# A change to a kernel

A Trainium2 kernel in raw Bass. Each change is traced through the code before it is run; then its result is given, and at the end why.

## The inputs

From the reference program:

~~~python
D_MODEL = 1024
BATCH = 1
SEQ = 512
DEPTH = 1
DEC_BATCH = 8
DEC_SEQ = 4
PAST_LEN = 4096
PAGE_SIZE = 128
SB_HEADS = 8
SB_HEAD_DIM = 64
SB_WIDTH = SB_HEADS * SB_HEAD_DIM
Q_BLOCK = 128
SB_BIAS_START = -2.0
RET_HEADS = 4
RET_QK_DIM = 128
RET_V_DIM = 256
RET_QK_WIDTH = RET_HEADS * RET_QK_DIM
RET_V_WIDTH = RET_HEADS * RET_V_DIM
RET_CHUNK = 128
ROPE_BASE = 10000.0
PEER_HEADS = 8
PEER_HALF = 128
PEER_QUERY_DIM = 2 * PEER_HALF
N_KEYS = 128
N_EXPERTS = N_KEYS * N_KEYS
PEER_TOPK = 16
PLE_DIM = 256
RMS_EPS = 1e-6
PROJ_SIZES = (SB_WIDTH, SB_WIDTH, SB_WIDTH, RET_QK_WIDTH, RET_QK_WIDTH, RET_V_WIDTH, RET_V_WIDTH, D_MODEL, D_MODEL)
PROJ_SPLITS = tuple(int(s) for s in np.cumsum(PROJ_SIZES)[:-1])
PROJ_WIDTH = int(sum(PROJ_SIZES))
kernel_name = "stickbreak_retention_peer_hybrid_step"
F32 = jnp.float32
~~~

The reference program's inputs, by name, type and shape:

~~~text
x_prompt: float32 [1, 512, 1024]
x_sample: float32 [8, 4, 1024]
cache_k: float32 [1, 320, 128, 8, 64]
cache_v: float32 [1, 320, 128, 8, 64]
state_ret: float32 [1, 8, 4, 128, 256]
page_table: int32 [8, 32]
p_prompt: float32 [1, 1, 512, 256]
p_sample: float32 [1, 8, 4, 256]
norm_mix_g: float32 [1, 1024]
w_in: float32 [1, 1024, 6656]
q_norm_g: float32 [1, 64]
k_norm_g: float32 [1, 64]
sb_bias: float32 [1, 8]
ret_norm_g: float32 [1, 4, 256]
w_a_up: float32 [1, 512, 1024]
w_b_up: float32 [1, 1024, 1024]
w_out: float32 [1, 1024, 1024]
norm_ffn_g: float32 [1, 1024]
peer_w_q: float32 [1, 1024, 2048]
peer_sub_keys: float32 [1, 8, 2, 128, 128]
peer_u: float32 [1, 16384, 1024]
peer_v: float32 [1, 16384, 1024]
norm_ple_g: float32 [1, 1024]
w_ple_gate: float32 [1, 1024, 1024]
w_ple: float32 [1, 256, 1024]
~~~

## The kernel

This version passes the check below. Parts that the changes do not touch are left out, as marked.

~~~python
from contextlib import ExitStack
import concourse.bass as bass
from concourse import mybir
F32 = mybir.dt.float32
I32 = mybir.dt.int32
U32 = mybir.dt.uint32
ALU = mybir.AluOpType
ACT = mybir.ActivationFunctionType
AX = mybir.AxisListType
P = 128
D = 1024
DC = D // P
SEQ = 512
PT = SEQ // P
DECB, DECT = 8, 4
NS = DECB * DECT
TILES = PT + 1
TOK = SEQ + NS
H, HD = 8, 64
HP = H // 2
RH, RK, RV = 4, 128, 256
PAGES = 32
PEER_H, TOPK, NKEY = 8, 16, 128
# ... lines 24 to 83 left out
    half = RK // 2
# ... lines 85 to 92 left out
W_AT = 5120
W_SIZE = DC * 512
W_BUFS = 3
HT_AT = W_AT + W_BUFS * W_SIZE
OAT_AT = HT_AT + DC * TOK
R = OAT_AT + HP * TOK
ARENA = R + 28800
def bass_decoder_step(nc, ins, outs, consts):
    ctx = ExitStack()
    with ctx:
        arena = ctx.enter_context(nc.sbuf_tensor("arena", [P, ARENA], F32))
        ps = ctx.enter_context(nc.psum_tensor("ps", [P, 8, 512], F32))
        def sem(name):
            return ctx.enter_context(nc.semaphore(name))
        def mem(at, *shape, parts=P, first=0):
            n = 1
            for k in shape:
                n *= k
            v = arena[first:first + parts, at:at + n]
            if len(shape) == 1:
                return v
            names = "abcd"[:len(shape)]
            pattern = "p (" + " ".join(names) + ") -> p " + " ".join(names)
            return v.rearrange(pattern, **dict(zip(names, shape)))
        def const(name, *shape):
            at, n = CONST_AT[name]
            return mem(at, *(shape or (n,)))
        def bcast(ap, *shape):
            return ap.to_broadcast([*shape])
        ident = const("ident")
# ... lines 123 to 132 left out
        bias_col = mem(param(1), 1)
        stat = mem(param(64), 64)
        stat2 = mem(param(64), 64)
        table = ctx.enter_context(nc.sbuf_tensor("table", [1, DECB * PAGES], I32))
# ... lines 137 to 158 left out
        def load_weights(sp, upto):
            while next_load[0] < min(upto, len(order)):
# ... lines 161 to 166 left out
                dst = mem(W_AT + (k % W_BUFS) * W_SIZE, c, n)
# ... lines 168 to 214 left out
        def transposed_to(dve, dst, uses, gain=None):
# ... lines 216 to 225 left out
        def mean_square_root(act, dve_link, ready, squares, junk, src, done, n):
            for t in range(TILES):
# ... lines 228 to 231 left out
                act.activation(stat2[0:rows(t), t:t + 1], stat[0:rows(t), t:t + 1], ACT.Sqrt,
                               bias=const("eps")[0:rows(t), :], scale=1.0 / D).then_inc(done, 1)
# ... lines 234 to 238 left out
        with nc.Block() as block:
# ... lines 240 to 259 left out
            def _(act):
                act.wait_ge(consts_in, 16)
                mean_square_root(act, None, x_in, sq0, mem(HT_AT, D), lambda t: X0[:, t, :], root0, lambda t: 16 * (t + 1))
            @block.vector
            def _(dve):
                link = chained(dve, dve_chain)
                for t in range(TILES):
                    n = rows(t)
                    dve.wait_ge(root0, t + 1)
                    link(dve.reciprocal(stat[0:n, 8 + t:9 + t], stat2[0:n, t:t + 1]))
                    dve.tensor_scalar(XN0[0:n, t, :], X0[0:n, t, :], stat[0:n, 8 + t:9 + t], None,
                                      ALU.mult).then_inc(xn0, 1)
                dve.wait_ge(small_in, 16 * 10)
                dve.wait_ge(root0, TILES)
                transposed_to(dve, hT, uses, mix_gain)
            @block.tensor
            def _(pe):
                pe.wait_ge(consts_in, 16)
                transposes(pe, lambda t: XN0[:, t, :], uses, xn0, lambda t: t + 1)
# ... lines 279 to 281 left out
        SAMPLE_AT = R + 28000
        QTs = mem(SAMPLE_AT, HP, NS)
        KTs = mem(SAMPLE_AT + HP * NS, HP, NS)
        Vs = mem(SAMPLE_AT + 2 * HP * NS, 512)
# ... lines 286 to 288 left out
        s1_sq, s1_sum, s1_root, s1_tok = (sem("s1_" + n) for n in ("squares", "sums", "roots", "tokens"))
        kst = [sem(f"k_stored{n}") for n in range(3)]
        def project(pe, w, t, use, x=hT, nd=DC):
# ... lines 292 to 301 left out
        with nc.Block() as block:
            @block.sync
            def _(sp):
                for n in range(NQK):
                    c, t = groups[n]
                    if c == 1:
                        sp.wait_ge(s1_tok, n + 1)
                        dst = outs["k_prompt"][0, 0, cols(t)] if t < PT else outs["k_sample"][0].rearrange("b t h d -> (b t) h d")
                        sp.dma_start(dst.rearrange("n h d -> n (h d)"), QK[0:rows(t), n % 3, :]).then_inc(kst[n % 3], 16)
                for t in range(TILES):
                    b, before = proj[NQK + t]
                    sp.wait_ge(bank_free[b], before + 1)
                    dst = outs["v_prompt"][0, 0, cols(t)] if t < PT else outs["v_sample"][0].rearrange("b t h d -> (b t) h d")
# ... lines 315 to 334 left out
            def _(act):
                def evacuate(n):
                    c, t = groups[n]
                    bank = reader_waits(act, turn[n])
                    full = (QT, KT)[c][:, :, cols(t)] if t < PT else (QTs, KTs)[c]
                    freed(act.activation(full, bank.rearrange("p (c n) -> p c n", c=4)[:, :, 0:rows(t)],
                                         ACT.Copy, scale=(HD ** -0.5 if c == 0 else 1.0)), turn[n])
                for n, (c, t) in enumerate(groups):
                    r = rows(t)
                    bank = reader_waits(act, proj[n])
                    if c < 2:
# ... lines 346 to 349 left out
                        act.activation(stat2[0:r, (n % 2) * 8:(n % 2) * 8 + 8], stat[0:r, (n % 2) * 8:(n % 2) * 8 + 8], ACT.Sqrt,
                                       bias=const("eps")[0:r, :], scale=1.0 / HD).then_inc(s1_root, 1)
                    else:
                        freed(act.activation(V[:, t, :] if t < PT else Vs[0:NS, :], bank[0:r, :], ACT.Copy), proj[n])
# ... lines 354 to 356 left out
            def _(dve):
                link = chained(dve, dve_chain)
                for n in range(NQK):
# ... lines 360 to 365 left out
                    dve.tensor_reduce(stat[0:r, so:so + 8], SQ[0:r, n % 2, :].rearrange("p (h d) -> p h d", h=H), AX.X,
                                      ALU.add).then_inc(s1_sum, 1)
                    bank = reader_waits(dve, proj[n])
                    g = qk_gain[0:r, c:c + 1, :].to_broadcast([r, H, HD])
                    qg = QG[0:r, n % 2, :].rearrange("p (h d) -> p h d", h=H)
                    freed(dve.tensor_tensor(qg, bank[0:r, :].rearrange("p (h d) -> p h d", h=H), g, ALU.mult), proj[n])
                    dve.wait_ge(s1_root, n + 1)
                    link(dve.reciprocal(stat[0:r, 16 + so:24 + so], stat2[0:r, so:so + 8]))
                    dve.wait_ge(bank_free[proj[n][0]], proj[n][1] + 1)
                    if n >= 3:
                        dve.wait_ge(bank_full[turn[n - 3][0]], turn[n - 3][1] + 1)
                        if groups[n - 3][0] == 1:
# ... lines 378 to 383 stand in the diff
        Z2 = mem(R + 17152, 2, ZW)
        E2 = mem(R + 19712, 2, ZW)
        SP2 = mem(R + 22272, 2, ZW)
        A2 = mem(R + 24832, 2, ZW)
        z_put, e_abs, e_exp, e_ln, sp_put, arg_put, a_put = (
            sem("pa_" + n) for n in ("z", "abs", "exp", "ln", "softplus", "arg", "weights"))
        score = {(h, j): take(j) for h in range(H) for j in range(PT)}
        suffix = {}
        for h in range(H):
            for j in range(PT - 1, -1, -1):
# ... lines 394 to 399 stand in the diff
                    lo = 64 * (h % 2)
                    for j in range(PT):
                        bank = pe_claims(pe, score[h, j])
                        filled(pe.matmul(bank[:, 0:WID[j]], KT[lo:lo + 64, h // 2, cols(j)],
                                         QT[lo:lo + 64, h // 2, j * P:], start=True, stop=True), score[h, j])
                def suffixes(h):
                    pe.wait_ge(sp_put, h + 1)
                    for j in range(PT - 1, -1, -1):
                        bank = pe_claims(pe, suffix[h, j])
                        last = pe.matmul(bank[:, 0:WID[j]], const("tri"), SP2[:, h % 2, OFF[j]:OFF[j] + WID[j]],
                                         start=True, stop=(j == PT - 1))
                        for k in range(j + 1, PT):
                            last = pe.matmul(bank[:, (k - j) * P:WID[j]], const("ones")[:, 0:P],
                                             SP2[:, h % 2, OFF[k]:OFF[k] + WID[k]], start=False, stop=(k == PT - 1))
                        filled(last, suffix[h, j])
                def outputs(h):
                    lo = 64 * (h % 2)
                    bank = pe_claims(pe, attn_out[h])
                    pe.wait_ge(a_put, h + 1)
# ... lines 419 to 422 left out
                scores(0)
                for h in range(H):
                    if h + 1 < H:
                        scores(h + 1)
# ... lines 427 to 431 left out
            def _(dve):
                link = chained(dve, dve_chain)
                def logits(h):
                    if h >= 2:
                        dve.wait_ge(arg_put, h - 1)
                    for j in range(PT):
                        bank = reader_waits(dve, score[h, j])
                        z = Z2[:, h % 2, OFF[j]:OFF[j] + WID[j]]
                        first = dve.scalar_tensor_tensor(out=z[:, 0:P], in0=bank[:, 0:P], scalar=bias_row[:, h:h + 1],
                                                         in1=const("diag_mask"), op0=ALU.add, op1=ALU.min)
# ... lines 442 to 449 left out
                    dve.sem_inc(z_put, 1)
                def softplus(h):
                    dve.wait_ge(e_ln, h + 1)
                    dve.scalar_tensor_tensor(out=SP2[:, h % 2, :], in0=Z2[:, h % 2, :], scalar=0.0, in1=E2[:, h % 2, :],
                                             op0=ALU.max, op1=ALU.add).then_inc(sp_put, 1)
                def arguments(h):
                    for j in range(PT - 1, -1, -1):
                        bank = reader_waits(dve, suffix[h, j])
                        z = Z2[:, h % 2, OFF[j]:OFF[j] + WID[j]]
                        freed(dve.tensor_tensor(z, z, bank[:, 0:WID[j]], ALU.subtract), suffix[h, j])
                    for j in range(PT):
                        dve.wait_ge(bank_free[suffix[h, j][0]], suffix[h, j][1] + 1)
                    dve.sem_inc(arg_put, 1)
                logits(0)
                for h in range(H):
                    if h + 1 < H:
                        if h >= 1:
                            dve.wait_ge(a_put, h)
                        logits(h + 1)
# ... lines 469 to 471 left out
            def _(act):
                act.preload_act_table_set("natural_log_exp_and_others")
                def softplus_parts(h):
                    act.wait_ge(z_put, h + 1)
                    if h >= 2:
                        act.wait_ge(sp_put, h - 1)
                    e = E2[:, h % 2, :]
                    act.activation(e, Z2[:, h % 2, :], ACT.Abs).then_inc(e_abs, 1)
                    act.wait_ge(e_abs, h + 1)
                    act.activation(e, e, ACT.Exp, scale=-1.0).then_inc(e_exp, 1)
                    act.wait_ge(e_exp, h + 1)
                    act.activation(e, e, ACT.Ln, bias=1.0).then_inc(e_ln, 1)
                def weights(h):
                    act.wait_ge(arg_put, h + 1)
                    if h >= 2:
                        act.wait_ge(bank_full[7], attn_out[h - 2][1] + 1)
                    act.activation(A2[:, h % 2, :], Z2[:, h % 2, :], ACT.Exp).then_inc(a_put, 1)
                def keep(h):
                    lo = 64 * (h % 2)
                    bank = reader_waits(act, attn_out[h])
                    freed(act.activation(oaT[lo:lo + 64, h // 2, 0:SEQ], bank[lo:lo + 64, :], ACT.Copy), attn_out[h])
                softplus_parts(0)
                for h in range(H):
                    weights(h)
                    if h + 1 < H:
                        softplus_parts(h + 1)
# ... lines 498 to 504 stand in the diff
        AdT = mem(R + 22528, 4, P)
        Od = mem(R + 23040, 512)
# ... lines 507 to 514 stand in the diff
            sem("d_" + n) for n in ("zn_full", "z_free", "z_put", "ln_put", "softplus_put", "act_step"))
        scanned, new_total, total_put, carry_full, carry_put, arg_put = (
            sem("d_" + n) for n in ("scanned", "new_total", "total_put", "carry_full", "carry_put", "argument_put"))
        a_put, a_turned, a_kept, values_used = (
            sem("d_" + n) for n in ("weights_put", "weights_turned", "weights_kept", "values_used"))
        an_put, an_turned, an_kept, o_copied, o_turned, o_kept, q_zero = (
            sem("d_" + n) for n in ("new_weights_put", "new_weights_turned", "new_weights_kept", "o_copied",
                                    "o_turned", "o_kept", "q_zero"))
# ... lines 523 to 651 stand in the diff
                dve.memset(qb_flat, 0.0).then_inc(q_zero, 1)
                for g in range(1, 4):
                    for buf in (An, AnT, Vs):
                        dve.memset(buf[32 * g:32 * g + 32, :], 0.0).then_inc(q_zero, 1)
                dve.wait_ge(q_zero, 10)
# ... lines 657 to 667 stand in the diff
                                             op1=ALU.min).then_inc(z_put, 1)
                    dve.wait_ge(ln_put, b * 3 + 1)
                    dve.scalar_tensor_tensor(out=En[0:NS, :], in0=Zn[0:NS, :], scalar=0.0, in1=En[0:NS, :],
                                             op0=ALU.max, op1=ALU.add).then_inc(sp_put, 1)
                    dve.wait_ge(sp_put, b * 3 + 1)
                    dve.tensor_tensor_scan(Cn[0:NS, ::-1], const("ones")[0:NS, 0:NS], En[0:NS, ::-1], 0.0,
                                           ALU.mult, ALU.add).then_inc(scanned, 1)
                    dve.wait_ge(scanned, b * 3 + 1)
# ... lines 676 to 706 stand in the diff
        VB = mem(R + 6912, TILES, D)
        RAW = mem(R + 17152, 2, 512)
        RC = mem(R + 18176, 2, 512)
        RS = mem(R + 19200, 2, 512)
        QR = mem(R + 20224, 3, 512)
        raw_put, cos_put, sin_put, rot_put = (sem("rope_" + n) for n in ("raw", "cos", "sin", "out"))
        groups = [(c, t) for c in range(4) for t in range(TILES)]
# ... lines 714 to 721 left out
        with nc.Block() as block:
            @block.sync
            def _(sp):
                load_weights(sp, load_no["vb1"] + 4)
            @block.tensor
            def _(pe):
                def turn_back(n):
# ... lines 729 to 731 left out
                    for h in range(RH):
                        last = pe.transpose(bank[:, h * P:h * P + rows(t)], rotated(n)[0:rows(t), h * P:(h + 1) * P],
                                            ident[0:rows(t), 0:rows(t)])
# ... lines 735 to 740 left out
            def _(act):
                def evacuate(n):
                    c, t = groups_rope[n]
                    bank = reader_waits(act, turn4[n])
                    freed(act.activation((QBT, KBT)[c][:, :, cols(t)],
                                         bank.rearrange("p (c n) -> p c n", c=4)[:, :, 0:rows(t)], ACT.Copy), turn4[n])
                for n, (c, t) in enumerate(groups_rope):
                    r = rows(t)
                    bank = reader_waits(act, proj4[n])
                    if c < 2:
                        if n >= 2:
                            act.wait_ge(sin_put, n - 1)
                        freed(act.activation(RAW[0:r, n % 2, :], bank[0:r, :], ACT.Copy,
                                             scale=(1.0 if c == 0 else RK ** -0.5)), proj4[n])
# ... lines 755 to 759 left out
            def _(dve):
                for n in range(NQK):
# ... lines 762 to 770 left out
                    dve.tensor_tensor(pc, RAW[0:r, n % 2, :].rearrange("p (a d) -> p a d", a=2 * RH), cosr, ALU.mult).then_inc(cos_put, 1)
                    dve.tensor_tensor(pr, raw[:, :, ::-1, :], sinr, ALU.mult).then_inc(sin_put, 1)
# ... lines 773 to 777 left out
                    dve.tensor_tensor(rotated(n)[0:r, :], RC[0:r, n % 2, :], RS[0:r, n % 2, :], ALU.add).then_inc(rot_put, 1)
        import math
        OB = mem(R + 12032, TILES, D)
        SD = mem(R + 17152, 2, P)
        QS = mem(R + 17408, 2, P)
        KD = mem(R + 17664, 2, P)
        ST = mem(R + 17920, RH, RV)
# ... lines 785 to 802 left out
        sd_put, qs_put, kd_put, st_put, ob_sq, gain_in = (
            sem("ret_" + n) for n in ("scores_decayed", "q_decayed", "k_decayed", "state", "squares", "gain"))
        qss_put, qm_put, km_put, sds_put, so_put = (sem("rets_" + n) for n in ("q", "q_masked", "k_masked", "scores", "state"))
        sb_in = [sem(f"state_in{k}") for k in range(2)]
        so_out = [sem(f"state_out{k}") for k in range(2)]
        ob_put = sem("ob_put")
        with nc.Block() as block:
            @block.sync
            def _(sp):
                sp.dma_start(gain_ret, ins["ret_norm_g"][0].rearrange("(a h) d -> a (h d)", a=1).to_broadcast([P, D])).then_inc(gain_in, 16)
# ... lines 813 to 871 left out
            def _(act):
# ... lines 873 to 889 left out
                act.activation(stat2[0:NS, NW:NW + RH], stat[0:NS, NW:NW + RH], ACT.Sqrt, bias=const("eps")[0:NS, :],
                               scale=1.0 / RV).then_inc(ob_put, 1)
            @block.vector
            def _(dve):
                def state(m):
# ... lines 895 to 897 left out
                    if c == 0:
                        ins_ = dve.tensor_copy(ST[:, h, :], bank[:, 0:RV])
                    else:
                        ins_ = dve.scalar_tensor_tensor(out=ST[:, h, :], in0=ST[:, h, :], scalar=gamma_p[h], in1=bank[:, 0:RV],
# ... lines 902 to 905 left out
                for m, (c, h) in enumerate(work):
# ... lines 907 to 909 left out
                    ins_ = dve.tensor_tensor(SD[:, m % 2, :], bank[:, 0:P], const("decay", RH, P)[:, h, :], ALU.mult)
# ... lines 911 to 962 left out
            def _(sp):
                load_weights(sp, load_no["gb1"] + 4)
# ... lines 965 to 1015 left out
        SG = mem(R + 4352, TILES, 512)
        M = mem(R + 17152, TILES, D)
        MTMP = mem(R + 22272, 2, 512)
        seq = [("gp0", 0), ("bu0", 0), ("gp1", 1), ("bu1", 1), ("ga0", 0), ("au", 0), ("ga1", 1), ("au", 1)]
        proj7 = {(k, t): take(4 * (k % 2) + (TILES * (k // 2) + t) % 4) for k in range(len(seq)) for t in range(TILES)}
        for k, (name, _) in enumerate(seq):
            last_use[name] = proj7[k, PT]
        gate_put, product, merged = sem("merge_gate"), sem("merge_product"), sem("merged")
        with nc.Block() as block:
            @block.sync
            def _(sp):
                load_weights(sp, load_no["ga1"] + 4)
            @block.tensor
            def _(pe):
                for k, (name, n) in enumerate(seq):
                    for t in range(TILES):
                        w = weights_there(pe, name)
                        if name == "au":
                            w4 = w.rearrange("p a b -> p (a b)").rearrange("p (c n) -> p c n", c=HP)[:, :, n * 512:(n + 1) * 512]
                            project(pe, w4, t, proj7[k, t], oaT, HP)
                        else:
                            project(pe, w, t, proj7[k, t], OBT if name[0:2] == "bu" else hT)
            @block.scalar
            def _(act):
                for k in range(0, len(seq), 2):
                    for t in range(TILES):
                        bank = reader_waits(act, proj7[k, t])
                        if k:
                            act.wait_ge(product, TILES * (k // 2 - 1) + t + 1)
                        freed(act.activation(SG[0:rows(t), t, :], bank[0:rows(t), :], ACT.Sigmoid), proj7[k, t])
            @block.vector
            def _(dve):
                for k in range(1, len(seq), 2):
                    n = seq[k][1]
                    for t in range(TILES):
# ... lines 1051 to 1055 left out
                        dst = M[0:r, t, n * 512:(n + 1) * 512]
                        if k < 4:
                            ins_ = dve.tensor_tensor(dst, bank[0:r, :], SG[0:r, t, :], ALU.mult)
                        else:
                            if m >= 2 * TILES + 2:
                                dve.wait_ge(merged, m - 2 * TILES - 1)
                            ins_ = dve.tensor_tensor(MTMP[0:r, m % 2, :], bank[0:r, :], SG[0:r, t, :], ALU.mult)
# ... lines 1063 to 1079 left out
        with nc.Block() as block:
            @block.sync
            def _(sp):
                sp.dma_start(X[:, 0:PT, :], ins["x_prompt"][0].rearrange("(t p) d -> p t d", p=P)).then_inc(x8_in, 16)
                sp.dma_start(X[0:NS, PT, :], ins["x_sample"].rearrange("b t d -> (b t) d")).then_inc(x8_in, 16)
                sp.dma_start(gain_ffn, ins["norm_ffn_g"].to_broadcast([P, D])).then_inc(gain8_in, 16)
                load_weights(sp, min(load_no["wo1"] + 4, load_no["pg0"]))
            @block.tensor
            def _(pe):
                pe.wait_ge(consts_in, 16)
                transposes(pe, lambda t: M[:, t, :], turn8, consts_in, lambda t: 16)
                pe.wait_ge(m_ready, 2 * TILES)
                for n in range(2):
                    w = weights_there(pe, f"wo{n}")
                    for t in range(TILES):
                        project(pe, w, t, proj8[n, t], MT)
                transposes(pe, lambda t: H2[:, t, :], turn8b, h2_put, lambda t: t + 1)
# ... lines 1097 to 1119 left out
            def _(act):
                for t in range(TILES):
                    for n in range(2):
                        b, before = proj8[n, t]
                        act.wait_ge(bank_free[b], before + 1)
                    act.activation(SQ8[0:rows(t), :], X[0:rows(t), t, :], ACT.Square,
                                   accum_out=stat[0:rows(t), t:t + 1]).then_inc(sq8, 1)
                    act.wait_ge(sq8, t + 1)
                    act.activation(stat2[0:rows(t), t:t + 1], stat[0:rows(t), t:t + 1], ACT.Sqrt,
                                   bias=const("eps")[0:rows(t), :], scale=1.0 / D).then_inc(root8, 1)
# ... lines 1130 to 1135 left out
        S = mem(S_AT, SLOTS, 2, NKEY)
# ... lines 1137 to 1145 left out
        with nc.Block() as block:
            @block.sync
            def _(sp):
                sp.dma_start(KEYS, ins["peer_sub_keys"][0].rearrange("h c n d -> n (h c) d")).then_inc(keys9_in, 16)
                load_weights(sp, load_no["pg0"])
            @block.tensor
            def _(pe):
# ... lines 1153 to 1158 left out
                def scores(nb):
# ... lines 1160 to 1188 left out
            def _(act):
                for k in range(4):
                    bank = reader_waits(act, key_turn[k])
                    freed(act.activation(KEYT[:, 4 * k:4 * k + 4, :], bank.rearrange("p (c n) -> p c n", c=4), ACT.Copy), key_turn[k])
                for nb in range(NB):
                    bank = reader_waits(act, q_use[nb])
                    if nb >= 2:
                        act.wait_ge(bank_full[s_use[nb - 2][0]], s_use[nb - 2][1] + 1)
                    freed(act.activation(QP[:, nb % 2, :], bank, ACT.Copy), q_use[nb])
                    bank = reader_waits(act, qs_use[nb])
                    freed(act.activation(QPs[:, nb, :], bank[:, 0:NS], ACT.Copy), qs_use[nb])
            @block.vector
            def _(dve):
# ... lines 1202 to 1206 left out
                for nb in range(NB):
                    h, c = nb // 2, nb % 2
                    bank = reader_waits(dve, s_use[nb])
                    dst = S[:, 0:PT * PEER_H, c, :].rearrange("p (t h) n -> p t h n", h=PEER_H)[:, :, h, :]
# ... lines 1211 to 1244 left out
        with nc.Block() as block:
# ... lines 1246 to 1266 left out
            def _(dve):
                def topk(i, p):
                    count = [0]
                    def step(ins_, wait=True, apart=False):
                        ins_.then_inc(tk_step, 1)
                        count[0] += 1
                        if wait:
                            dve.wait_ge(tk_step, i * TK_STEPS + count[0])
                            if apart:
                                dve.sem_inc(tk_turn, 1)
# ... lines 1277 to 1313 left out
                def gelu(i, p, used):
                    count = [0]
                    def step(ins_):
                        ins_.then_inc(gl_step, 1)
                        count[0] += 1
                        dve.wait_ge(gl_step, i * GL_STEPS + count[0])
# ... lines 1320 to 1406 left out
        with nc.Block() as block:
            @block.sync
            def _(sp):
                load_weights(sp, len(order))
                sp.dma_start(PB[:, 0:PT, :], ins["p_prompt"][0, 0].rearrange("(t p) d -> p t d", p=P)).then_inc(p_in, 16)
                sp.dma_start(PB[0:NS, PT, :], ins["p_sample"][0].rearrange("b t d -> (b t) d")).then_inc(p_in, 16)
                for n in range(2):
                    for t in range(TILES):
                        sp.wait_ge(y_put, TILES * n + t + 1)
                        dst = outs["y_prompt"][0, cols(t), :] if t < PT else outs["y_sample"].rearrange("b t d -> (b t) d")
                        store(sp, dst[:, n * 512:(n + 1) * 512], X[0:rows(t), t, n * 512:(n + 1) * 512])
                sp.wait_ge(stored, 16 * n_stored[0])
# ... lines 1419 to 1497 left out
def kernel(**inputs):
# ... lines 1499 to 1503 left out
    arrays, ins, outs = {}, {}, {}
# ... lines 1505 to 1507 left out
        ins[name] = nc.dram_tensor(f"in_{name}_dram", a.shape, _mybir.dt.from_np(a.dtype), kind="ExternalInput").ap()
# ... lines 1509 to 1511 left out
    for name, shape in _OUTS:
        outs[name] = nc.dram_tensor(f"out_{name}_dram", shape, _mybir.dt.float32, kind="ExternalOutput").ap()
# ... lines 1514 to 1516 left out
~~~

## The check

Each version is built for the chip and then run in the instruction-level simulator with its race detector on. The run must end, and the outputs must be finite and agree with the reference within bounds. A version can fail by a data race, a semaphore race, a deadlock, NaN or inf, wrong values, a read of memory that it has not written, or a refusal by the build. The simulator fills memory that was never written with NaN and refuses most reads of bytes that still belong to an earlier tile. The race detector takes semaphore waits and drains, with what follows from them, as order. Queue order serves between TensorE's matmuls and transposes, except in the row-tile case below; on another engine it does not order a compute instruction's write after an earlier compute instruction's read, whatever the distance. It also counts as data races, when nothing orders them, two engines on one PSUM bank and 32-partition quadrant, reads included; two matmuls from different row tiles of one tiling mode into one bank and quadrant; and two Pool instructions in which different Q7 cores both read or both write the same 16 partitions, the cores being counted from each operand's start partition. A wait on an engine's compute instruction covers its earlier compute instructions. Most reads of SBUF or PSUM bytes last written under another tensor's name are refused, padding included.

## Change 1, to the kernel above

~~~diff
--- before.py
+++ after.py
@@ -378,6 +378,16 @@
                             dve.wait_ge(kst[n % 3], 16 * sum(1 for m in range(n - 2) if groups[m][0] == 1 and m % 3 == n % 3))
                     inv = stat[0:r, 16 + so:24 + so].unsqueeze(2).to_broadcast([r, H, HD])
                     dve.tensor_tensor(QK[0:r, n % 3, :].rearrange("p (h d) -> p h d", h=H), qg, inv, ALU.mult).then_inc(s1_tok, 1)
+        KP = mem(R, 4, 4, 512)
+        keys_in = [sem(f"keys_in{r}") for r in range(4)]
+        values_in = [sem(f"values_in{r}") for r in range(4)]
+        def page_ids(sp, b, half, r):
+            return [sp.value_load(table[0:1, bass.ds(b * PAGES + half * 16 + 4 * g + r, 1)],
+                                  min_val=0, max_val=ins["cache_k"].shape[1] - 1) for g in range(4)]
+        def load_pages(sp, cache, ids, dst, landed):
+            pages = ins[cache][0].rearrange("n p h d -> n p (h d)")
+            for g in range(4):
+                sp.dma_start(dst[:, g, :], pages[bass.ds(ids[g], 1)].rearrange("a p d -> p (a d)")).then_inc(landed, 16)
         WID = [(PT - j) * P for j in range(PT)]
         OFF = [sum(WID[:j]) for j in range(PT)]
         ZW = sum(WID)
@@ -394,6 +404,10 @@
                 suffix[h, j] = take(4 + len(suffix) % 3)
         attn_out = {h: take(7) for h in range(H)}
         with nc.Block() as block:
+            @block.sync
+            def _(sp):
+                for r in range(4):
+                    load_pages(sp, "cache_k", page_ids(sp, 0, 1, r), KP[:, r, :, :], keys_in[r])
             @block.tensor
             def _(pe):
                 def scores(h):
@@ -498,7 +512,6 @@
                     if h >= 1:
                         keep(h - 1)
                 keep(H - 1)
-        KP = mem(R, 4, 4, 512)
         VP = mem(R + 8192, 4, 4, 512)
         KPT = mem(R + 16384, 2, HP, 512)
         Zd, Ed, Cd, Ad = (mem(R + 20480 + 512 * n, 512) for n in range(4))
@@ -507,8 +520,6 @@
         Qb = mem(R + 23552, HP, NS)
         Zn, En, Cn, An, AnT = (mem(R + 23680 + NS * n, NS) for n in range(5))
         tot = mem(R + 23840, 4)
-        keys_in = [sem(f"keys_in{r}") for r in range(4)]
-        values_in = [sem(f"values_in{r}") for r in range(4)]
         q_block, keys_turned, keys_kept, scores_done = (
             sem("d_" + n) for n in ("q_block", "keys_turned", "keys_kept", "scores_done"))
         zn_full, z_free, z_put, ln_put, sp_put, act_step = (
@@ -523,129 +534,183 @@
         with nc.Block() as block:
             @block.sync
             def _(sp):
-                k_pages = ins["cache_k"][0].rearrange("n p h d -> n p (h d)")
-                v_pages = ins["cache_v"][0].rearrange("n p h d -> n p (h d)")
-                def page(pages, k):
-                    return pages[bass.ds(k, 1)].rearrange("a p d -> p (a d)")
-                with sp.Fori(0, DECB) as b:
-                    for half in (1, 0):
-                        for r in range(4):
-                            ids = [sp.value_load(table[0:1, bass.ds(b * PAGES + half * 16 + 4 * g + r, 1)],
-                                                 min_val=0, max_val=k_pages.shape[0] - 1) for g in range(4)]
-                            sp.wait_ge(keys_turned, b * (8 * HP) + HP * (4 * (1 - half) + r + 1))
-                            for g in range(4):
-                                sp.dma_start(KP[:, r, g, :], page(k_pages, ids[g])).then_inc(keys_in[r], 16)
-                            sp.wait_ge(values_used, b * 2 + (2 - half))
-                            for g in range(4):
-                                sp.dma_start(VP[:, r, g, :], page(v_pages, ids[g])).then_inc(values_in[r], 16)
+                def load_keys(b, half):
+                    for r in range(4):
+                        ids = page_ids(sp, b, half, r)
+                        sp.wait_ge(keys_turned, b * (8 * HP) + HP * (4 * (1 - half) + r + 1))
+                        load_pages(sp, "cache_k", ids, KP[:, r, :, :], keys_in[r])
+                def load_values(b, half):
+                    for r in range(4):
+                        ids = page_ids(sp, b, half, r)
+                        sp.wait_ge(values_used, b * 2 + (2 - half))
+                        load_pages(sp, "cache_v", ids, VP[:, r, :, :], values_in[r])
+                with sp.Fori(0, DECB - 1) as b:
+                    load_keys(b, 0)
+                    load_values(b, 1)
+                    load_keys(b + 1, 1)
+                    load_values(b, 0)
+                load_keys(DECB - 1, 0)
+                load_values(DECB - 1, 1)
+                load_values(DECB - 1, 0)
             @block.tensor
             def _(pe):
                 pe.sem_inc(keys_turned, 4 * HP)
                 pe.sem_inc(values_used, 1)
-                with pe.Fori(0, DECB) as b:
-                    def turn_keys(half, r):
-                        n = 4 * (1 - half) + r
-                        pe.wait_ge(keys_in[r], b * 128 + 64 * (2 - half))
-                        for hp in range(HP):
-                            pe.wait_ge(keys_kept, b * (8 * HP) + (HP * n + hp + 1))
-                            for g in range(4):
-                                last = pe.transpose(ps[:, hp, g * P:(g + 1) * P], KP[:, r, g, hp * P:(hp + 1) * P], ident)
-                            last.then_inc(keys_turned, 1)
-                    def scores(half, r):
-                        n = 4 * (1 - half) + r
-                        pe.wait_ge(keys_kept, b * (8 * HP) + (HP * n + 2 * HP))
-                        if r == 0:
-                            pe.wait_ge(z_free, b * 2 + (2 - half))
-                        for hp in range(HP):
-                            for g in range(4):
-                                last = pe.matmul(ps[32 * g:32 * g + 32, 4, r * P:(r + 1) * P], Qb[:, hp, :],
-                                                 KPT[:, r % 2, hp, g * P:(g + 1) * P], start=(hp == 0), stop=(hp == HP - 1),
-                                                 skip_group_check=True)
-                        last.then_inc(scores_done, 1)
+                def turn_keys(b, half, r):
+                    n = 4 * (1 - half) + r
+                    pe.wait_ge(keys_in[r], b * 128 + 64 * (2 - half))
+                    for hp in range(HP):
+                        pe.wait_ge(keys_kept, b * (8 * HP) + (HP * n + hp + 1))
+                        for g in range(4):
+                            last = pe.transpose(ps[:, hp, g * P:(g + 1) * P], KP[:, r, g, hp * P:(hp + 1) * P], ident)
+                        last.then_inc(keys_turned, 1)
+                def scores(b, half, r):
+                    n = 4 * (1 - half) + r
+                    pe.wait_ge(keys_kept, b * (8 * HP) + (HP * n + 2 * HP))
+                    if r == 0:
+                        pe.wait_ge(z_free, b * 2 + (2 - half))
+                    for hp in range(HP):
+                        for g in range(4):
+                            last = pe.matmul(ps[32 * g:32 * g + 32, 4, r * P:(r + 1) * P], Qb[:, hp, :],
+                                             KPT[:, r % 2, hp, g * P:(g + 1) * P], start=(hp == 0), stop=(hp == HP - 1),
+                                             skip_group_check=True)
+                    last.then_inc(scores_done, 1)
+                def new_scores(b):
                     pe.wait_ge(q_block, b * 2 + 2)
-                    pe.wait_ge(o_kept, b * 2 + 2)
                     for hp in range(HP):
                         last = pe.matmul(ps[0:NS, 5, 0:NS], Qb[:, hp, :], KTs[:, hp, :], start=(hp == 0), stop=(hp == HP - 1))
                     last.then_inc(zn_full, 1)
-                    for half in (1, 0):
-                        m = 1 - half
-                        turn_keys(half, 0)
-                        for r in range(4):
-                            if r < 3:
-                                turn_keys(half, r + 1)
-                            scores(half, r)
-                        if half == 1:
-                            pe.wait_ge(an_put, b + 1)
-                            pe.transpose(ps[0:NS, 5, P:2 * P], An, ident).then_inc(an_turned, 1)
-                            pe.wait_ge(an_kept, b + 1)
-                            pe.matmul(ps[0:NS, 7, :], AnT, Vs, start=True, stop=False,
-                                      skip_group_check=True)
-                        pe.wait_ge(total_put, b * 2 + (m + 1))
-                        pe.matmul(ps[:, 5, 0:1], const("spread")[0:NS, :], tot[0:NS, 2:3], start=True, stop=False)
-                        if half == 0:
-                            pe.matmul(ps[:, 5, 0:1], const("carry_all"), tot[:, 0:1], start=False, stop=False)
-                        pe.matmul(ps[:, 5, 0:1], const("carry_in"), tot[:, m:m + 1], start=False,
-                                  stop=True).then_inc(carry_full, 1)
-                        pe.wait_ge(a_put, b * 2 + (m + 1))
-                        pe.wait_ge(a_kept, b * 2 + (m + 1))
-                        for r in range(4):
-                            last = pe.transpose(ps[:, 6, r * P:(r + 1) * P], Ad[:, r * P:(r + 1) * P], ident)
-                        last.then_inc(a_turned, 1)
-                        pe.wait_ge(a_kept, b * 2 + (m + 2))
-                        for r in range(4):
-                            pe.wait_ge(values_in[r], b * 128 + 64 * (m + 1))
-                            for g in range(4):
-                                last = pe.matmul(ps[32 * g:32 * g + 32, 7, :], AdT[:, r, 32 * g:32 * g + 32], VP[:, r, g, :],
-                                                 start=(half == 1 and r == 0 and g > 0), stop=(half == 0 and r == 3),
-                                                 skip_group_check=True)
-                        last.then_inc(values_used, 1)
-                    pe.wait_ge(o_copied, b + 1)
+                def new_weights(b):
+                    pe.wait_ge(an_put, b + 1)
+                    pe.transpose(ps[0:NS, 5, P:2 * P], An, ident).then_inc(an_turned, 1)
+                def carry(b, half):
+                    m = 1 - half
+                    pe.wait_ge(total_put, b * 2 + (m + 1))
+                    pe.matmul(ps[:, 5, 64:65], const("spread")[0:NS, :], tot[0:NS, 2:3], start=True, stop=False)
+                    if half == 0:
+                        pe.matmul(ps[:, 5, 64:65], const("carry_all"), tot[:, 0:1], start=False, stop=False)
+                    pe.matmul(ps[:, 5, 64:65], const("carry_in"), tot[:, m:m + 1], start=False,
+                              stop=True).then_inc(carry_full, 1)
+                def turn_weights(b, half):
+                    m = 1 - half
+                    pe.wait_ge(a_put, b * 2 + (m + 2))
+                    pe.wait_ge(a_kept, b * 2 + (m + 1))
+                    for r in range(4):
+                        last = pe.transpose(ps[:, 6, r * P:(r + 1) * P], Ad[:, r * P:(r + 1) * P], ident)
+                    last.then_inc(a_turned, 1)
+                def weigh_values(b, half):
+                    m = 1 - half
+                    if half == 1:
+                        pe.wait_ge(o_copied, b + 1)
+                        pe.wait_ge(an_kept, b + 1)
+                        pe.matmul(ps[0:NS, 7, :], AnT, Vs, start=True, stop=False, skip_group_check=True)
+                    pe.wait_ge(a_kept, b * 2 + (m + 2))
+                    for r in range(4):
+                        pe.wait_ge(values_in[r], b * 128 + 64 * (m + 1))
+                        for g in range(4):
+                            last = pe.matmul(ps[32 * g:32 * g + 32, 7, :], AdT[:, r, 32 * g:32 * g + 32], VP[:, r, g, :],
+                                             start=(half == 1 and r == 0 and g > 0), stop=(half == 0 and r == 3),
+                                             skip_group_check=True)
+                    last.then_inc(values_used, 1)
+                def turn_output(b):
+                    pe.wait_ge(o_copied, b + 2)
+                    pe.wait_ge(o_kept, b * 2 + 2)
                     for hp in range(HP):
                         last = pe.matmul(ps[:, 5, 256 + 8 * hp:264 + 8 * hp], Od[:, hp * P:(hp + 1) * P],
                                          const("select")[:, 8 * hp:8 * hp + 8], start=True, stop=True)
                     last.then_inc(o_turned, 1)
+                def period(b, half, b2, half2):
+                    turn_keys(b2, half2, 0)
+                    turn_keys(b2, half2, 1)
+                    if half2 == 1:
+                        new_scores(b2)
+                    else:
+                        new_weights(b)
+                    scores(b2, half2, 0)
+                    carry(b, half)
+                    turn_keys(b2, half2, 2)
+                    scores(b2, half2, 1)
+                    turn_weights(b, half)
+                    turn_keys(b2, half2, 3)
+                    scores(b2, half2, 2)
+                    weigh_values(b, half)
+                    scores(b2, half2, 3)
+                    if half == 0:
+                        turn_output(b)
+                new_scores(0)
+                turn_keys(0, 1, 0)
+                for r in range(4):
+                    if r < 3:
+                        turn_keys(0, 1, r + 1)
+                    scores(0, 1, r)
+                with pe.Fori(0, DECB - 1) as b:
+                    period(b, 1, b, 0)
+                    period(b, 0, b + 1, 1)
+                period(DECB - 1, 1, DECB - 1, 0)
+                carry(DECB - 1, 0)
+                turn_weights(DECB - 1, 0)
+                weigh_values(DECB - 1, 0)
+                turn_output(DECB - 1)
             @block.scalar
             def _(act):
                 act.preload_act_table_set("natural_log_exp_and_others")
                 act.wait_ge(q_zero, 10)
                 act.sem_inc(a_kept, 1)
                 act.sem_inc(keys_kept, HP)
-                with act.Fori(0, DECB) as b:
-                    steps = [0]
-                    def step(ins_):
-                        ins_.then_inc(act_step, 1)
-                        steps[0] += 1
-                        act.wait_ge(act_step, b * 6 + steps[0])
-                    def keep_keys(half, r):
-                        n = 4 * (1 - half) + r
-                        act.wait_ge(scores_done, b * 8 + (n + 1))
-                        for hp in range(HP):
-                            act.wait_ge(keys_turned, b * (8 * HP) + (HP * n + hp + 1 + 4 * HP))
-                            act.activation(KPT[:, r % 2, hp, :], ps[:, hp, :], ACT.Copy).then_inc(keys_kept, 1)
-                    def softplus_parts(z, e, k):
-                        act.wait_ge(z_put, b * 3 + (k + 1))
-                        step(act.activation(e, z, ACT.Abs))
-                        step(act.activation(e, e, ACT.Exp, scale=-1.0))
-                        act.activation(e, e, ACT.Ln, bias=1.0).then_inc(ln_put, 1)
-                    for half in (1, 0):
-                        m = 1 - half
-                        for r in range(4):
-                            keep_keys(half, r)
-                            if half == 1 and r == 0:
-                                softplus_parts(Zn[0:NS, :], En[0:NS, :], 0)
-                            if half == 1 and r == 1:
-                                act.wait_ge(arg_put, b * 3 + 1)
-                                act.activation(An[0:NS, :], Cn[0:NS, :], ACT.Exp).then_inc(an_put, 1)
-                        softplus_parts(Zd, Ed, 1 + m)
-                        if half == 1:
-                            act.wait_ge(an_turned, b + 1)
-                            act.activation(AnT[0:NS, :], ps[0:NS, 5, P:P + NS], ACT.Copy).then_inc(an_kept, 1)
-                        act.wait_ge(arg_put, b * 3 + (2 + m))
-                        act.activation(Ad, Cd, ACT.Exp).then_inc(a_put, 1)
-                        act.wait_ge(a_turned, b * 2 + (m + 1))
-                        act.activation(AdT.rearrange("p r n -> p (r n)"), ps[:, 6, :], ACT.Copy).then_inc(a_kept, 1)
+                act.sem_inc(o_copied, 1)
+                act.sem_inc(a_put, 1)
+                def keep_keys(b, half, r):
+                    n = 4 * (1 - half) + r
+                    act.wait_ge(scores_done, b * 8 + (n + 1))
+                    for hp in range(HP):
+                        act.wait_ge(keys_turned, b * (8 * HP) + (HP * n + hp + 1 + 4 * HP))
+                        act.activation(KPT[:, r % 2, hp, :], ps[:, hp, :], ACT.Copy).then_inc(keys_kept, 1)
+                def softplus_parts(z, e, b, k):
+                    act.wait_ge(z_put, b * 3 + (k + 1))
+                    act.activation(e, z, ACT.Abs).then_inc(act_step, 1)
+                    act.wait_ge(act_step, b * 6 + (2 * k + 1))
+                    act.activation(e, e, ACT.Exp, scale=-1.0).then_inc(act_step, 1)
+                    act.wait_ge(act_step, b * 6 + (2 * k + 2))
+                    act.activation(e, e, ACT.Ln, bias=1.0).then_inc(ln_put, 1)
+                def new_weights(b):
+                    act.wait_ge(arg_put, b * 3 + 1)
+                    act.activation(An[0:NS, :], Cn[0:NS, :], ACT.Exp).then_inc(an_put, 1)
+                def weights(b, half):
+                    m = 1 - half
+                    act.wait_ge(arg_put, b * 3 + (2 + m))
+                    act.activation(Ad, Cd, ACT.Exp).then_inc(a_put, 1)
+                    act.wait_ge(a_turned, b * 2 + (m + 1))
+                    act.wait_ge(values_used, b * 2 + (m + 1))
+                    act.activation(AdT.rearrange("p r n -> p (r n)"), ps[:, 6, :], ACT.Copy).then_inc(a_kept, 1)
+                def copy_output(b):
                     act.wait_ge(values_used, b * 2 + 3)
                     act.activation(Od, ps[:, 7, :], ACT.Copy).then_inc(o_copied, 1)
+                def period(b, half, b2, half2):
+                    keep_keys(b2, half2, 0)
+                    softplus_parts(Zd, Ed, b, 2 - half)
+                    keep_keys(b2, half2, 1)
+                    if half2 == 0:
+                        act.wait_ge(an_turned, b + 1)
+                        act.activation(AnT[0:NS, :], ps[0:NS, 5, P:P + NS], ACT.Copy).then_inc(an_kept, 1)
+                    keep_keys(b2, half2, 2)
+                    weights(b, half)
+                    if half2 == 1:
+                        softplus_parts(Zn[0:NS, :], En[0:NS, :], b2, 0)
+                    keep_keys(b2, half2, 3)
+                    if half2 == 1:
+                        new_weights(b2)
+                        copy_output(b)
+                softplus_parts(Zn[0:NS, :], En[0:NS, :], 0, 0)
+                for r in range(4):
+                    keep_keys(0, 1, r)
+                new_weights(0)
+                with act.Fori(0, DECB - 1) as b:
+                    period(b, 1, b, 0)
+                    period(b, 0, b + 1, 1)
+                period(DECB - 1, 1, DECB - 1, 0)
+                softplus_parts(Zd, Ed, DECB - 1, 2)
+                weights(DECB - 1, 0)
+                copy_output(DECB - 1)
             @block.vector
             def _(dve):
                 qb_flat = Qb.rearrange("p a b -> p (a b)")
@@ -657,11 +722,12 @@
                 dve.sem_inc(z_free, 1)
                 dve.sem_inc(o_kept, 2)
                 dve.sem_inc(scores_done, 2)
-                with dve.Fori(0, DECB) as b:
+                def queries(b):
                     for j in range(2):
                         own = qb_flat[64 * j:64 * j + 64, DECT * j:DECT * j + 1]
                         dst = bass.AP(own.tensor, own.offset, [list(own.ap[0]), [NS + 2 * DECT, HP], [1, DECT]])
                         dve.tensor_copy(dst, QTs[64 * j:64 * j + 64, :, bass.ds(b * DECT, DECT)]).then_inc(q_block, 1)
+                def new_keys(b):
                     dve.wait_ge(zn_full, b + 1)
                     dve.scalar_tensor_tensor(out=Zn[0:NS, :], in0=ps[0:NS, 5, 0:NS], scalar=bias_col[0:NS, :],
                                              in1=const("new_mask")[0:NS, bass.ds(b * NS, NS)], op0=ALU.add,
@@ -676,31 +742,48 @@
                     dve.tensor_copy(tot[0:NS, 2:3], Cn[0:NS, 0:1]).then_inc(new_total, 1)
                     dve.wait_ge(new_total, b + 1)
                     dve.tensor_tensor(Cn[0:NS, :], Zn[0:NS, :], Cn[0:NS, :], ALU.subtract).then_inc(arg_put, 1)
-                    for half in (1, 0):
-                        m = 1 - half
-                        dve.wait_ge(scores_done, b * 8 + (4 * m + 6))
-                        dve.tensor_scalar(Zd, ps[:, 4, :], bias_col, None, ALU.add).then_inc(z_put, 1)
-                        dve.wait_ge(z_put, b * 3 + (2 + m))
-                        dve.sem_inc(z_free, 1)
-                        dve.wait_ge(ln_put, b * 3 + (2 + m))
-                        dve.scalar_tensor_tensor(out=Ed, in0=Zd, scalar=0.0, in1=Ed, op0=ALU.max,
-                                                 op1=ALU.add).then_inc(sp_put, 1)
-                        dve.wait_ge(sp_put, b * 3 + (2 + m))
-                        if half == 0:
-                            dve.wait_ge(a_put, b * 2 + 1)
-                        dve.tensor_tensor_scan(Cd[:, ::-1], const("ones"), Ed[:, ::-1], 0.0, ALU.mult,
-                                               ALU.add).then_inc(scanned, 1)
-                        dve.wait_ge(scanned, b * 3 + (2 + m))
-                        dve.tensor_copy(tot[:, m:m + 1], Cd[:, 0:1]).then_inc(total_put, 1)
-                        dve.wait_ge(carry_full, b * 2 + (m + 1))
-                        dve.tensor_copy(tot[:, 3:4], ps[:, 5, 0:1]).then_inc(carry_put, 1)
-                        dve.wait_ge(carry_put, b * 2 + (m + 1))
-                        dve.scalar_tensor_tensor(out=Cd, in0=Zd, scalar=tot[:, 3:4], in1=Cd, op0=ALU.subtract,
-                                                 op1=ALU.subtract).then_inc(arg_put, 1)
+                def logits(b, half):
+                    m = 1 - half
+                    dve.wait_ge(scores_done, b * 8 + (4 * m + 6))
+                    dve.tensor_scalar(Zd, ps[:, 4, :], bias_col, None, ALU.add).then_inc(z_put, 1)
+                    dve.wait_ge(z_put, b * 3 + (2 + m))
+                    dve.sem_inc(z_free, 1)
+                def sums(b, half):
+                    m = 1 - half
+                    dve.wait_ge(ln_put, b * 3 + (2 + m))
+                    dve.scalar_tensor_tensor(out=Ed, in0=Zd, scalar=0.0, in1=Ed, op0=ALU.max,
+                                             op1=ALU.add).then_inc(sp_put, 1)
+                    dve.wait_ge(sp_put, b * 3 + (2 + m))
+                    dve.wait_ge(a_put, b * 2 + (m + 1))
+                    dve.tensor_tensor_scan(Cd[:, ::-1], const("ones"), Ed[:, ::-1], 0.0, ALU.mult,
+                                           ALU.add).then_inc(scanned, 1)
+                    dve.wait_ge(scanned, b * 3 + (2 + m))
+                    dve.tensor_copy(tot[:, m:m + 1], Cd[:, 0:1]).then_inc(total_put, 1)
+                    dve.wait_ge(carry_full, b * 2 + (m + 1))
+                    dve.tensor_copy(tot[:, 3:4], ps[:, 5, 64:65]).then_inc(carry_put, 1)
+                    dve.wait_ge(carry_put, b * 2 + (m + 1))
+                    dve.scalar_tensor_tensor(out=Cd, in0=Zd, scalar=tot[:, 3:4], in1=Cd, op0=ALU.subtract,
+                                             op1=ALU.subtract).then_inc(arg_put, 1)
+                def output(b):
                     dve.wait_ge(o_turned, b + 1)
                     for j in range(2):
                         src = ps[64 * j:64 * j + 64, 5, 256:288].rearrange("p (a j t) -> p a j t", a=HP, j=2)[:, :, j, :]
                         dve.tensor_copy(oaT[64 * j:64 * j + 64, :, bass.ds(b * DECT + SEQ, DECT)], src).then_inc(o_kept, 1)
+                queries(0)
+                new_keys(0)
+                with dve.Fori(0, DECB - 1) as b:
+                    logits(b, 1)
+                    sums(b, 1)
+                    logits(b, 0)
+                    queries(b + 1)
+                    sums(b, 0)
+                    new_keys(b + 1)
+                    output(b)
+                logits(DECB - 1, 1)
+                sums(DECB - 1, 1)
+                logits(DECB - 1, 0)
+                sums(DECB - 1, 0)
+                output(DECB - 1)
         QBT = mem(R, RH, TOK)
         KBT = mem(R + 2176, RH, TOK)
         KB = mem(R + 4352, TILES, 512)
~~~

### Trace

1. The diff, in order.
- KP at R (8192 floats), `keys_in`, `values_in`, `page_ids` and `load_pages` move ahead of the prompt attention block.
- The prompt block gains a sync queue that loads batch 0's half 1 keys into KP, raising `keys_in[r]` to 64.
- The old KP and semaphore lines go.
- The decode sync queue is re-rolled: keys (b,0), values (b,1), keys (b+1,1), values (b,0).
- The tensor queue becomes a software pipeline of `period`s. The carry column moves from `ps[:,5,0:1]` to `ps[:,5,64:65]`.
- The scalar queue is pipelined, with head starts `o_copied` 1 and `a_put` 1, and AdT gains a wait on `values_used`.
- The vector queue is split into `queries`, `new_keys`, `logits`, `sums` and `output`.

2. Does early KP land on live bytes? KP covers R to R+8191. The prompt block's Z2 starts at R+17152 and A2 ends by R+24832+2560 = R+27392; QTs sits at R+28000. QT, KT, V, QK, SQ and QG have left-out addresses. KT, QT and V are read in the prompt block, so an overlap would be a race with `scores` or `outputs`. Z2 at R+17152 suggests live tensors below it: QT and KT at HP*SEQ = 2048 floats each and V at 4*512 = 2048 make 6144; QK takes 1536, SQ and QG 1024 each. The phase before may use R to R+17151 for X0 (5120), XN0 and the rest. Their placement is not printed. The decode block put KP at R, VP at R+8192 and KPT at R+16384, all after QT, KT and V died. If QT began at R the change would collide outright, but later phases show layouts such as `VB = mem(R + 6912, ...)`, 5120 long and ending at R+12032, and QBT at R. The printed lines place only the samples; 17152−8192 = 8960 floats hold QT, KT and V (6144), with 2816 left. The prompt layout stays undecided here.

3. Key load counts. Batch 0 half 1 brings `keys_in[r]` to 64; `turn_keys(0,1,r)` waits b*128+64*(2−1) = 64. Half 0 waits 128, loaded by `load_keys(0,0)`. For b=1 half 1 the wait is 192, from `load_keys(b+1,1)`; the last, (7,0), waits 1024 = 16 loads × 64. Reuse: `load_keys(0,0)` r waits 4*(4+r+1) on `keys_turned`, which starts at 16, so 4(r+1) real turns: slot r has been turned. Earlier increments on one slot are complete, since the turn waits for all 64. Closed.

4. Values. `load_values(b,1)` waits b*2+1, `load_values(b,0)` b*2+2; `values_used` starts at 1. For (0,0) one real use is needed. Queue order on sync: keys(1,1) needs turns of (0,0), which occur in period(0,1,0,0) before `weigh_values(0,1)`; `values_in` for (0,1) was already issued. Next, values(0,0) needs use 1 and feeds `weigh_values(0,0)`. No cycle here.

5. Head of the pipeline. Tensor `new_scores(0)` waits `q_block` 2, given by `queries(0)`. Scalar softplus k=0 waits `z_put` 1 from `new_keys(0)`; `ln_put` 1 returns, then the scan yields `arg_put` 1. Vector `new_keys` proceeds with no further PE need. Scalar keeps 4 groups: `keep_keys(0,1,r)` waits `scores_done` n+1 against a start of 2, so r=2 needs one real score. `scores(0,1,0)` waits `keys_kept` 8 (start 4 plus 4) and `z_free` 1, pre-given. `turn_keys` r=1 hp waits 4+hp+1, met by keep 0. Closed.

6. Period(0,1,0,0) on three queues. PE: turn n=4, n=5, `new_weights(0)` (`an_put` 1), score n=4, which waits `z_free` 2 from vector `logits(0,1)` after `scores_done` 6 = 4 real. Scalar: keep n=4 (`scores_done` 5), softplus k=1 (`z_put` 2), keep n=5 (`scores_done` 6, 4 real), `an_turned` 1, `an_kept`, keep n=6 (`scores_done` 7, 5 real). PE turn n=5 hp needs `keys_kept` 20+hp+1, so keep n=4: fine. PE score 4 needs `keys_kept` 24. Then `carry(0,1)`: `total_put` 1 from vector `sums`, needing `ln_put` 2, done. Turn 6, score 5 (`keys_kept` 28). Scalar keep n=6 needs real score 5th, n=4. `weights` waits `arg_put` 2, then `a_turned` 1. PE `turn_weights(0,1)` waits `a_put` 0+0+2, start 1 plus one. Reached after score 5, which needs only keep 5. Scalar then keeps n=7, needing `scores_done` 8 = 6 real, n=5: done. PE turn 7, score 6 (`keys_kept` 32), `weigh_values(0,1)` (`o_copied` 1, `an_kept` 1, `a_kept` 2), score 7 (keep 7). Closed.

7. Period(0,0,1,1). PE turns n=0,1 of b=1, waiting 32+1 upward; turn 1 needs keep 0. `new_scores(1)` waits `q_block` 4: vector `queries(1)` follows `logits(0,0)`, which needs `scores_done` 10 = all 8 real. Score (1,1,0) waits `z_free` 3, after `logits(0,0)`. `carry(0,0)` waits `total_put` 2, from `sums` needing `ln_put` 3; scalar gives k=2 after keep 0, but `ln_put` 3 here counts k=0,1,2. Vector `sums` reads `a_put` 2, one real: the first Exp. Scalar: keep 0, softplus 2, keep 1, keep 2 (score 0), `weights(0,0)` (`arg_put` 3, `a_turned` 2, `values_used` 2). PE `turn_weights(0,0)` waits `a_put` 3. Then softplus k=0 of b=1 waits `z_put` 4: vector `new_keys(1)` runs after `sums(0,0)`; `zn_full` 2 came. keep 3 needs score 1, done. Scalar `new_weights(1)` waits `arg_put` 4; `copy_output(0)` waits `values_used` 3. PE: turn 3, score 2, weigh, score 3, `turn_output(0)`: `o_copied` 2, `o_kept` 2. Vector `output(0)` waits `o_turned` 1. No cycle.

8. Is `queries(b+1)` writing Qb while scores of (b,0) still read? `logits(b,0)` first waits `scores_done` b*8+10, the eighth real score, and `new_scores(b)` precedes that. Closed.

9. PSUM bank 5 is now shared by new scores, An turn, carry and outputs. `new_scores(1)` writes partitions 0–31; does a reader overlap? Prior vector read of column 64 for carry (0,1) precedes `carry_put`, before `queries(1)`. `carry(0,0)` writes bank 5 while vector `new_keys(1)` reads Zn? That read follows `sums(0,0)`, which waits for carry. In reverse, `carry(0,0)` does not clear data, so columns 0–31 survive; hence the shift to 64. `new_weights` turn then carry(0,1): scalar reads `ps[0:32,5,128:160]` after `an_turned` 1, and PE goes on through score 4 to `carry(0,1)`, whose matmul writes `ps[:,5,64:65]`. What orders the read before it? Carry waits `total_put` 1, from `sums(0,1)`, needing `ln_put` 2, which precedes the AnT copy. Score n=4 needs `keys_kept` 24, keep 4, also before the copy; `a_put`, `scores_done` and `keys_in` give nothing later. The first wait beyond the copy is `turn_keys` n=6, after carry.

10. Can those truly coincide? An turn issues after turn n=5, which needs keep 4. Scalar reaches the copy after keep 5, that is after softplus k=1. Score 4 (16 small matmuls) and carry follow the An turn with no wait on `an_kept`. Scalar copy and carry touch bank 5, partitions 0–31, with no path either way: carry needs `total_put`, the copy needs `an_turned`. The old text had `pe.wait_ge(an_kept, b + 1)` before carry; now it stands in `weigh_values`, after it. This is unordered on every schedule the detector examines.

11. Other bank 5 pair: vector's carry read precedes PE `turn_output` by `arg_put`, then `a_put`. Vector's Zn read of (1) precedes `new_weights(1)` by `an_put`. AdT reuse is covered by `values_used`, Od by PE's earlier `turn_output` through `values_used` 3 of the next batch. These close.

12. Forecast: the counts appear deadlock-free and the values consistent. The scalar read of bank 5 against the `carry(b,1)` write, same quadrant, lacks an order; the Trainium skill's PSUM page makes such a pair a collision even at disjoint columns. A KP overlap, if any, would also be a race. A data race is expected first.

Verdict before the run: it fails with a data race (chance of passing: 8 in 100).

### Result

The version failed with a data race.

~~~text
PsumBankConflict: PSUM bank conflict (core 0): PE WRITE(ps) and the earlier Activation READ(ps) both use PSUM bank 5, partitions 0-31, and nothing orders them: the earlier instruction is Activation instruction #117 and engine PE is only synchronized with Activation instructions through #112.
Prior Instruction I-4419 : ACT Activation wait:S[d_new_weights_turned]>=R[Activation_tmp_4416] out=[dt.float32@arena_set+47744:[[52736, 32], [1, 32]]] in=[dt.float32@ps_set+2688:[[4096, 32], [1, 32]], 0, 1, 0] func=ActivationFunctionType.Copy  update:S[d_new_weights_kept]++1
Current Instruction I-3684 :  PE Matmult wait:S[d_total_put]>=R[PE_tmp_3681] out=[dt.float32@ps_set+2624:[[4096, 128], [1, 1]]] in=[dt.float32@arena_set+47778:[[52736, 32], [1, 1]], dt.float32@arena_set+2724:[[52736, 32], [1, 128]]] start_tensor_calc=True stop_tensor_calc=False tile_size=(32, 128) tile_position=(0, 0) 
~~~

## Trying a fix

Steps 9 and 10 found this fault: Activation #117 is the AnT copy `d_new_weights_turned` releases, and the PE write waiting on `d_total_put` is `carry(b, 1)`, synchronized only through #112. `carry` must wait on `an_kept`. The same slip, unseen there: `new_weights(b)` may write bank 5 while `output(b - 1)` reads it; it needs `o_kept`.

~~~diff
--- before.py
+++ after.py
@@ -583,7 +583,10 @@
                 def new_weights(b):
                     pe.wait_ge(an_put, b + 1)
+                    pe.wait_ge(o_kept, b * 2 + 2)
                     pe.transpose(ps[0:NS, 5, P:2 * P], An, ident).then_inc(an_turned, 1)
                 def carry(b, half):
                     m = 1 - half
+                    if half == 1:
+                        pe.wait_ge(an_kept, b + 1)
                     pe.wait_ge(total_put, b * 2 + (m + 1))
                     pe.matmul(ps[:, 5, 64:65], const("spread")[0:NS, :], tot[0:NS, 2:3], start=True, stop=False)
~~~

The copy needs only keep 5, softplus k=1 and the An turn, all reachable before `carry(b, 1)`, so the `an_kept` wait cannot close a cycle. `output(b - 1)` needs `o_turned` b, issued before `new_weights(b)`; the head start of 2 gives `o_kept` 2b+2. Both bank 5 pairs become ordered. The remaining risk is a hidden fault in left-out lines or another pipelined pair; the counts retraced close. Chance of passing: 87 in 100.

The patched version passed the check.

The pass confirms that the patched version is ordered, ends and agrees; it was not run on a chip. The patch cures the fault: `carry(b, 1)` follows the AnT copy. It gives up that overlap, while the early key load and the pipeline stay. The added `o_kept` wait was not tested alone, so its need rests on the code. The later waits on `an_kept` in `weigh_values` and on `o_kept` in `turn_output` are now redundant.

## Why change 1 failed

The rule that decides, from the Trainium skill's PSUM page: two engines on one bank and quadrant need an order, disjoint columns and reads included. Before the change, `pe.wait_ge(an_kept, b + 1)` stood between the An transpose and carry, and `pe.wait_ge(o_kept, b * 2 + 2)` stood before each batch's new scores.

On a chip, an actual overlap would raise `PSUM_COLLISION` and spoil the read; whether timing makes them meet is not run.

The trace in hindsight. The trace's forecast was right, by the true cause: step 10, with the missing `an_kept` wait. Step 9 is false in "The first wait beyond the copy is `turn_keys` n=6": that turn waits `keys_kept` 25 to 28, which keep 5 meets before the copy; the first is `a_put` 2 in `turn_weights`. Step 11 is false in "`values_used` 3 of the next batch": `copy_output(1)` waits 5. Both leave the finding intact. Step 11 also omits a bank 5 pair that does not close: nothing orders the transpose of `new_weights(b + 1)`, which follows `turn_output(b)`, after the vector reads in `output(b)`. Step 2 rested on left-out lines; the patched version keeps the early KP load and passed, so the check finds no overlap race there. No deadlock appears in that pass either, which agrees with steps 3 to 7.

To carry over. When a software pipeline moves a PE wait on an evacuation to a later stage, check every PE write into that bank and quadrant issued before the wait's new place, whatever columns it uses.
